# A change to a kernel

A Trainium2 kernel in Tile. Each change is traced through the code before it is run; then its result is given, and at the end why.

## The inputs

From the reference program:

~~~python
D_MODEL = 1024
BATCH = 1
SEQ = 512
DEPTH = 2
CHUNK = 64
Q_BLOCK = 128
PLE_DIM = 256
RMS_EPS = 1e-6
SB_HEADS = 8
SB_HEAD_DIM = 64
SB_WIDTH = SB_HEADS * SB_HEAD_DIM
DA_HEADS = 4
DA_HEAD_DIM = 64
DA_V_DIM = 2 * DA_HEAD_DIM
DA_QK_WIDTH = DA_HEADS * 2 * DA_HEAD_DIM
DA_WIDTH = DA_HEADS * DA_V_DIM
ROPE_THETA = 500000.0
ROPE_DIM = DA_HEAD_DIM // 4
N_GROUPS = 4
EXPERTS_PER_GROUP = 8
N_EXPERTS = N_GROUPS * EXPERTS_PER_GROUP
TOP_K = 2
EXPERT_HIDDEN = 256
MOE_BLOCK = 256
IN_SIZES = (SB_WIDTH, SB_WIDTH, SB_WIDTH, DA_QK_WIDTH, DA_QK_WIDTH, DA_WIDTH, D_MODEL, D_MODEL)
IN_WIDTH = sum(IN_SIZES)
IN_OFFSETS = tuple(int(o) for o in np.cumsum(IN_SIZES)[:-1])
kernel_name = "hybrid_stickbreak_diffattn_hmoe_block"
_drawn_inputs = setup_inputs
def setup_inputs(seed: int = 0) -> dict:
    key = jax.random.key(seed)
    ks = jax.random.split(key, 26)
    D = D_MODEL
    def nrm(k, shape, scale):
        return jax.random.normal(k, shape, jnp.float32) * scale
    def gain(k, shape):
        return 1.0 + 0.02 * jax.random.normal(k, shape, jnp.float32)
    offset = jax.random.randint(ks[2], (BATCH, 1), 0, 4096, dtype=jnp.int32)
    positions = (offset + jnp.arange(SEQ, dtype=jnp.int32)[None, :]).astype(jnp.int32)
    return {
        "x": nrm(ks[0], (BATCH, SEQ, D), 1.0),
        "p": nrm(ks[1], (DEPTH, BATCH, SEQ, PLE_DIM), 1.0),
        "positions": positions,
        "g_mix": gain(ks[3], (DEPTH, D)),
        "w_in": nrm(ks[4], (DEPTH, D, IN_WIDTH), D ** -0.5),
        "lam_q1": nrm(ks[5], (DEPTH, DA_HEAD_DIM), 0.1),
        "lam_k1": nrm(ks[6], (DEPTH, DA_HEAD_DIM), 0.1),
        "lam_q2": nrm(ks[7], (DEPTH, DA_HEAD_DIM), 0.1),
        "lam_k2": nrm(ks[8], (DEPTH, DA_HEAD_DIM), 0.1),
        "g_subln": gain(ks[9], (DEPTH, DA_V_DIM)),
        "w_br_a": nrm(ks[10], (DEPTH, SB_WIDTH, D), SB_WIDTH ** -0.5),
        "w_br_b": nrm(ks[11], (DEPTH, DA_WIDTH, D), DA_WIDTH ** -0.5),
        "w_o": nrm(ks[12], (DEPTH, D, D), D ** -0.5),
        "g_ffn": gain(ks[13], (DEPTH, D)),
        "w_router_group": nrm(ks[14], (DEPTH, D, N_GROUPS), D ** -0.5),
        "b_router_group": nrm(ks[15], (DEPTH, N_GROUPS), 0.01),
        "w_router_expert": nrm(ks[16], (DEPTH, D, N_EXPERTS), D ** -0.5),
        "b_router_expert": nrm(ks[17], (DEPTH, N_EXPERTS), 0.01),
        "w_exp_gate": nrm(ks[18], (DEPTH, N_EXPERTS, D, EXPERT_HIDDEN), D ** -0.5),
        "w_exp_up": nrm(ks[19], (DEPTH, N_EXPERTS, D, EXPERT_HIDDEN), D ** -0.5),
        "w_exp_down": nrm(ks[20], (DEPTH, N_EXPERTS, EXPERT_HIDDEN, D), EXPERT_HIDDEN ** -0.5),
        "g_ple": gain(ks[21], (DEPTH, D)),
        "w_ple": nrm(ks[22], (DEPTH, PLE_DIM, D), PLE_DIM ** -0.5),
        "w_ple_gate": nrm(ks[23], (DEPTH, D, D), D ** -0.5),
        "g_final": gain(ks[24], (D,)),
    }
def setup_inputs(seed=0):
    import zlib
    import numpy as np
    out = dict(_drawn_inputs(seed))
    spreads = {}
    factors = {'b_router_group': 4.077, 'g_ple': 15.944, 'g_final': 8.113, 'b_router_expert': 2.849}
    for name, (base, spread) in spreads.items():
        noise = np.random.default_rng([zlib.crc32(name.encode()), seed]).standard_normal(out[name].shape)
        drawn = base * np.exp(spread * noise) if base else spread * noise
        out[name] = __import__('jax').numpy.asarray(drawn.astype(out[name].dtype))
    for name, factor in factors.items():
        out[name] = (out[name] * factor).astype(out[name].dtype)
    return out
~~~

## The kernel

This version passes the check below. Parts that the changes do not touch are left out, as marked.

~~~python
import math
from contextlib import ExitStack
import numpy as np
import concourse.bass as bass
import concourse.tile as tile
from concourse import mybir
from concourse.bass import ds
from concourse._compat import with_exitstack
F32 = mybir.dt.float32
F32R = mybir.dt.float32r
BF = mybir.dt.bfloat16
I32 = mybir.dt.int32
AF = mybir.ActivationFunctionType
OP = mybir.AluOpType
AX = mybir.AxisListType
PSUM = bass.MemoryType.PSUM
DRAM = bass.MemoryType.DRAM
L = 2
S = 512
D = 1024
NT = S // 128
KT = D // 128
EPS = 1e-6
NG = 4
EG = 8
NE = NG * EG
HID = 256
CAP = 64
NP = NE // 2
BIG = 2048.0
NEG = -1e30
INV_FREQ = [1.0, 0.1939227432012558, 0.03760603070259094, 0.007292664609849453,
            0.0014142135623842478, 0.00027424818836152554, 5.3182957344688475e-05,
            1.0313385246263351e-05]
PAIRED = [(0, 0), (0, 1), (1, 0), (1, 1), (0, 2), (1, 2), (0, 3), (1, 3)]
PARTS = [(0, 2), (2, 1), (3, 1)]
EXPERT_SLOTS = [0, 1, 2, 3, 15, 16, 11, 12, 10, 6, 17, 18, 5, 4, 9, 7, 8, 20]
# ... lines 38 to 44 stand in the diff
        self.hi, self.lo = hi, lo
    def __getitem__(self, key):
        return Pair(self.hi[key], self.lo[key])
@with_exitstack
def trunk(ctx: ExitStack, tc: tile.TileContext, a, out):
    nc = tc.nc
    const = ctx.enter_context(tc.tile_pool(name="const", bufs=1))
    base = -(-nc.sbuf_base // 64) * 64
    nc.alloc_sbuf_tensor("arena", [128, 19 * 2048], F32, align_bytes=64)
    taken = [0]
    ps = ctx.enter_context(tc.tile_pool(name="ps", bufs=1, space=PSUM))
    dram = ctx.enter_context(tc.tile_pool(name="dram", bufs=1, space=DRAM))
    td = dram.tile([S, D], F32, name="td")
    xd = dram.tile([S, D], F32, name="xd")
    ybuf = dram.tile([2 * S, D], F32, name="ybuf")
    odd = [False]
    places = [None]
    def at(i, shape, dt, name):
        taken[0] += 1
        return nc.alloc_sbuf_tensor_at(f"{name}{taken[0]}", shape, dt, offset=base + int(i * 8192)).ap()
    def place(i):
        if odd[0] and i < 4:
            return i + 15
        return i - 15 if odd[0] and 14 < i < 19 else i
    def slot(i, shape, dt, name):
        if i == 20:
            return places[0].tile(shape, dt, name=name, tag="s20", bufs=1)
        return at(place(i), shape, dt, name)
    def p_proj():
        return ps.tile([128, 512], F32, name="proj", tag="proj", bufs=2)
    banks_z, reader_z = [0], {}
    def p_z():
        banks_z[0] += 1
        return ps.tile([128, 512], F32, name="z", tag="z", bufs=4)
    def not_alone(first, other):
        if other is not None:
            tc.add_manual_dep(first.ins, other.ins.name,
                              mybir.DependencyInfo(mybir.DependencyClass.NoSync, mybir.DependencyReason.DATA),
                              reason="two products side by side")
    def p_av():
        return ps.tile([128, 512], F32, name="av", tag="av", bufs=2)
    def mm3(o, lhs, rhs, start, stop, **kw):
        nc.tensor.matmul(o, lhs.hi, rhs.hi, start=start, stop=False, **kw)
        nc.tensor.matmul(o, lhs.hi, rhs.lo, start=False, stop=False, **kw)
        return nc.tensor.matmul(o, lhs.lo, rhs.hi, start=False, stop=stop, **kw)
    def mm(o, lhs, rhs, n):
        for k in range(n):
            r = mm3(o, lhs(k), rhs(k), k == 0, k == n - 1)
        return r
    def warm(n):
        p = p_z()
        for i in range(n):
            last = nc.tensor.matmul(p, onesb, onesb[:, None, :].to_broadcast([128, 4, 128]), start=True, stop=True)
        return last
    def f(ap):
        return ap.bitcast(F32)
    split_lo = [None]
    def split(src, dst, scale=None, eng=nc.vector):
        if scale is None:
            r = nc.scalar.activation(dst.hi, src, AF.Copy)
            split_lo[0] = eng.tensor_tensor(dst.lo, src, f(dst.hi), op=OP.subtract)
        else:
            r = nc.scalar.activation(dst.hi, src, AF.Copy, scale=scale)
            split_lo[0] = nc.vector.scalar_tensor_tensor(dst.lo, src, scale, f(dst.hi), op0=OP.mult, op1=OP.subtract)
        return r
    def sigmoid(dst, src):
        nc.scalar.activation(dst, src, AF.Abs)
        nc.scalar.activation(dst, dst, AF.Exp, scale=-1.0)
        nc.scalar.activation(dst, dst, AF.Ln, bias=1.0)
        nc.vector.scalar_tensor_tensor(dst, src, 0.0, dst, op0=OP.min, op1=OP.subtract)
        return nc.scalar.activation(dst, dst, AF.Exp)
    nc.scalar.preload_act_table_set("natural_log_exp_and_others")
    tmpc = ExitStack()
    temp = tmpc.enter_context(tc.tile_pool(name="temp", bufs=1, side="right"))
    ident = const.tile([128, 128], F32, name="ident")
    nc.vector.memset(ident, 0.0)
    nc.gpsimd.affine_select(ident, ident, pattern=[[1, 128]], compare_op=OP.not_equal, fill=1.0,
                            base=0, channel_multiplier=-1)
    identb = const.tile([128, 128], BF, name="identb")
    nc.vector.tensor_copy(identb, ident)
    scr = temp.tile([128, 128], F32, name="scr")
    nc.vector.memset(scr, -1.0)
    negones = const.tile([128, 128], F32R, name="negones")
    nc.vector.tensor_copy(negones, scr)
    scr2 = temp.tile([128, 128], F32, name="scr2")
    nc.gpsimd.affine_select(scr2, scr, pattern=[[-1, 128]], compare_op=OP.is_ge, fill=0.0,
                            base=0, channel_multiplier=1)
    negtri = const.tile([128, 128], F32R, name="negtri")
    nc.vector.tensor_copy(negtri, scr2)
    ones = temp.tile([128, 128], F32, name="ones")
    nc.vector.memset(ones, 1.0)
    onesb = const.tile([128, 128], BF, name="onesb")
    nc.vector.memset(onesb, 1.0)
    later = temp.tile([128, 128], F32, name="later")
    nc.gpsimd.affine_select(later, ones, pattern=[[1, 128]], compare_op=OP.is_gt, fill=0.0,
                            base=0, channel_multiplier=-1)
    laterb = const.tile([128, 128], BF, name="laterb")
    nc.vector.tensor_copy(laterb, later)
    maskb = const.tile([128, 128], BF, name="maskb")
    nc.vector.tensor_scalar(maskb, later, -1.0, -NEG, op0=OP.add, op1=OP.mult)
    qrow = const.tile([128, 128], BF, name="qrow")
    nc.vector.memset(qrow, 0.0)
    nc.vector.memset(qrow[0:1, :64], 1.0)
    krow = const.tile([128, 128], BF, name="krow")
    nc.vector.memset(krow, 0.0)
    nc.vector.memset(krow[0:1, 64:], NEG)
    zrow = const.tile([1, NT * (NG + NE)], BF, name="zrow")
    nc.vector.memset(zrow, 0.0)
    mhalf = const.tile([128, 1], F32, name="mhalf")
    nc.vector.memset(mhalf, -0.5)
    epsc = const.tile([128, 1], F32, name="epsc")
    nc.vector.memset(epsc, EPS)
    iota32 = const.tile([128, NE], F32, name="iota32")
    nc.gpsimd.iota(iota32, pattern=[[1, NE]], base=0, channel_multiplier=0,
                   allow_small_or_imprecise_dtypes=True)
    iotas = const.tile([128, CAP + 1], F32, name="iotarow")
    nc.gpsimd.iota(iotas, pattern=[[1, CAP + 1]], base=0, channel_multiplier=0,
                   allow_small_or_imprecise_dtypes=True)
# ... lines 163 to 169 left out
    gb = const.tile([128, D], F32, name="gb")
    gcol = const.tile([128, 2, KT], F32, name="gcol")
    rs = const.tile([128, NT], F32, name="rs")
    cos = const.tile([128, NT, 8], F32, name="cos")
    sin = const.tile([128, NT, 8], F32, name="sin")
    def rotary(temp, after):
        posi = temp.tile([128, NT], I32, name="posi")
        nc.sync.dma_start(posi, a["pos"])
        with tc.issue_after(after.ins):
            angles(temp, posi)
    def angles(temp, posi):
# ... lines 181 to 201 left out
        with tc.issue_after(last_sin.ins):
            nc.scalar.preload_act_table_set("natural_log_exp_and_others")
    neglam = const.tile([128, L], F32, name="neglam")
    def lambdas():
        nc.sync.dma_start(rb, a["rb"])
        nc.sync.dma_start(sub, a["subln"])
        wide = npool.tile([128, D], F32, name="wide", tag="xs", bufs=2)
# ... lines 209 to 217 left out
        nc.scalar.activation(lsum, lsum, AF.Exp)
        nc.vector.tensor_tensor(neglam, lsum[:, :, 1], lsum[:, :, 0], op=OP.subtract)
# ... lines 220 to 225 left out
    def norm(src, gain):
        pool = npool
        ss = pool.tile([128, 1], F32, name="ss", tag="ss", bufs=4)
        xs = pool.tile([128, D], F32, name="xs", tag="xs", bufs=2)
        nc.scalar.activation(xs, src, AF.Square, accum_out=ss)
        r = pool.tile([128, 1], F32, name="r", tag="r", bufs=4)
        nc.scalar.activation(r, ss, AF.Ln, scale=1.0 / D, bias=epsc[:, 0:1])
        nc.scalar.activation(r, r, AF.Exp, scale=-0.5)
        normed[0] = nc.vector.scalar_tensor_tensor(xs, src, r, gain, op0=OP.mult, op1=OP.mult)
# ... lines 235 to 248 left out
    def turn_in(xs, hT, t):
        for h, p in transposed(xs):
            split(p, hT.t[h][:, :, t * 128:(t + 1) * 128])
    class Stream:
        def __init__(self, srcs, raws, his=(7, 8), pieces=1, first=(), eng=nc.vector, pool=(), depth=None, quick=()):
            self.pool, self.pooled = pool, None
            self.eng = eng
            self.first = first
            self.srcs, self.raw, self.low, self.done, self.i = srcs, {}, {}, {}, 0
            self.raws, self.his, self.pieces = raws, his, pieces
# ... lines 259 to 261 left out
        def load(self, i, eng=nc.sync, parts=1):
            if i < len(self.srcs) and i not in self.raw:
                src, shape = self.srcs[i][:2]
                s = self.raws[i % len(self.raws)]
                self.raw[i] = slot(s, list(shape), F32, "raw")
                self.low[i] = None if s == 20 else slot(s, list(shape), F32R, "wlo")
                for c in range(parts):
                    n = shape[1] // parts
                    self.loaded = eng.dma_start(self.raw[i][:, c * n:(c + 1) * n], src[:, c * n:(c + 1) * n])
        def apart(self, r, lows, low):
            for o in lows:
                tc.declare_no_dep(r.ins, o.ins, reason="other bytes of the chunk")
                tc.declare_no_dep(low.ins, o.ins, reason="other bytes of the chunk")
            lows.append(low)
        def split(self, i, part=None, one=None):
            if part == "lo":
                w, raw = self.done[i], self.raw[i]
                n = raw.shape[1] // self.pieces
                lows = []
                for c in range(self.pieces):
                    c = slice(c * n, (c + 1) * n)
                    if one is None:
                        r = nc.gpsimd.tensor_tensor(w.lo[:, c], raw[:, c], f(w.hi[:, c]), op=OP.subtract)
                    else:
                        r = nc.vector.scalar_tensor_tensor(w.lo[:, c], raw[:, c], one, f(w.hi[:, c]),
                                                           op0=OP.mult, op1=OP.subtract)
                    self.apart(r, lows, r)
            elif i < len(self.srcs) and i not in self.done:
                self.load(i)
                shape = list(self.srcs[i][1])
                j = self.nsplit % len(self.his)
                self.nsplit += 1
                hi = self.first[i] if i < len(self.first) else self.his[j]
                w = Pair(slot(hi, shape, F32R, "whi"), self.low[i])
                n = max(1, shape[1] // (4 if i < len(self.first) else self.pieces))
                lows = []
                for c in range(shape[1] // n):
                    eng = nc.gpsimd if (i % 3, c) in self.pool else nc.vector if (i, c) in self.quick else self.eng
                    c = slice(c * n, (c + 1) * n)
                    if part == "hi":
                        nc.scalar.activation(w.hi[:, c], self.raw[i][:, c], AF.Copy)
                    elif len(self.srcs[i]) > 2:
                        self.hi = split(self.raw[i][:, c], w[:, c], self.srcs[i][2][:, c])
                        self.apart(self.hi, lows, split_lo[0])
                    else:
                        self.hi = split(self.raw[i][:, c], w[:, c], eng=nc.vector if i < len(self.first) else eng)
                        self.lo = split_lo[0]
                        self.apart(self.hi, lows, self.lo)
                self.done[i] = w
        def get(self, ahead=1):
            self.i += 1
            for j in range(ahead + 1):
                self.split(self.i - 1 + j)
            return self.done[self.i - 1]
        def ahead(self, less=0, split=False):
            if split:
                for j in range(len(self.his) - less):
                    self.split(self.i + j)
            for i in range(self.i, min(self.i + self.depth, len(self.srcs))):
                s = [self.raws[j % len(self.raws)] for j in range(i + 1)]
                if s[-1] in s[self.i - less:-1]:
                    break
                self.load(i)
    streams = [Stream([(a["win"][l, c], (128, KT, 256)) for c in range(20)]
                      + [(a["wo"][l, c], (128, KT, 256)) for c in range(4)], (5, 4, 9), pieces=2, first=(17, 15))
               for l in range(L)]
    for l in range(L):
# ... lines 329 to 335 stand in the diff
            warm(14)
            wk = first.enter_context(tc.tile_pool(name="first", bufs=1))
            xt = [wk.tile([128, D], F32, name=f"xt{t}") for t in range(NT)]
            for t in range(NT):
                nc.sync.dma_start(xt[t], a["x"][t * 128:(t + 1) * 128, :])
                if t == 0:
                    nc.sync.dma_start(gb, a["gains"][0])
                if t < 2:
                    ws1.load(t, parts=2 - t)
            for t in range(NT):
                turn_in(norm(xt[t], gb), hT, t)
            first.close()
        work = ctx.enter_context(ExitStack())
        wk = work.enter_context(tc.tile_pool(name=f"att{l}", bufs=1))
        split_at = [None]
        turn_n = {}
        def quarter(i, n, shape, name, dt=F32):
            turn_n[name] = turn_n.get(name, -1) + 1
            k = turn_n[name] % (n * len(i))
            return at(place(i[k // n]) + k % n / n, shape, dt, name)
        def values(s):
            v = slot(s, [128, NT, 512], F32, "v")
            ws = [ws1.get(), ws1.get(0)]
            for c, t in PAIRED:
                w = ws[c]
                p = (p_av if c else p_proj)()[:, :256]
                mm(p, lambda k: hT(k, t * 128, (t + 1) * 128), lambda k: w[:, k], KT)
                split_at[0] = nc.scalar.activation(v[:, t, c * 256:(c + 1) * 256], p, AF.Copy)
                if t == NT - 1:
                    ws1.ahead(1 - c, c == 0)
            return v
        class Heads:
            def __init__(self, s, i):
                u = at(place(s) + i / 2, [128, 2, 512], F32, "qk")
                self.q, self.k = u[:, 0], u[:, 1]
            def set(self, j, p):
                if j:
                    return nc.vector.tensor_copy(self.k, p)
                return nc.scalar.activation(self.q, p, AF.Copy, scale=0.125)
            def scores(self, os, left, right, keys_left):
                x, y = (self.k, self.q) if keys_left else (self.q, self.k)
                with tc.high_priority(offset=tc.cur_priority - 10):
                    for b, o in enumerate(os):
                        r = slice(64 * b, 64 * b + 64)
# ... lines 380 to 383 left out
        def sb_qk(i):
            u = Heads(17 + i // 2, i % 2)
            w = ws1.get()
            for j in range(2):
                p = p_proj()
                mm(p, lambda k: w[:, k, j * 128:(j + 1) * 128], lambda k: hT(k), KT)
# ... lines 390 to 392 left out
        def sb_pair(qk, v, yT, pair, between=None):
# ... lines 394 to 396 left out
            for kb in range(NT - 1, -1, -1):
# ... lines 398 to 404 left out
                for b, z in enumerate(zs):
                    lt = wk.tile([128, 512], F32, name="lt", tag="lt", bufs=3)[:, :n]
                    nc.scalar.activation(lt, z, AF.Abs)
                    nc.scalar.activation(lt, lt, AF.Exp, scale=-1.0)
                    nc.scalar.activation(lt, lt, AF.Ln, bias=1.0)
# ... lines 410 to 420 left out
                    nc.vector.tensor_tensor(sp[:, 1], lt, f(sp[:, 0]), op=OP.subtract)
# ... lines 422 to 430 left out
                for b, z in enumerate(zs):
                    w = quarter((10,), 4, [128, 512], "w")[:, :n]
                    exp = reader_z[zi + b] = nc.scalar.activation(w, z, AF.Exp)
# ... lines 434 to 444 left out
            split(av, yT[:, pair, :])
# ... lines 446 to 450 left out
        units = [sb_qk(0), sb_qk(1)]
        if l == 0:
            zero = slot(13, [128, D], F32, "zero")
# ... lines 454 to 456 left out
        for pair in range(4):
            sb_pair(units[pair], v, yaT, pair, (lambda: units.append(sb_qk(len(units)))) if 0 < pair < 3 else None)
        def da_tokens(tm, w, ts):
            for t in ts:
                p = p_proj()[:, :256]
                mm(p, lambda k: hT(k, t * 128, (t + 1) * 128), lambda k: w[:, k], KT)
                nc.scalar.activation(tm[:, t], p.rearrange("p (g d) -> p g d", g=4), AF.Copy)
        def da_rope(tm, t0, t1):
# ... lines 465 to 473 left out
            nc.vector.tensor_tensor(r1, ro[:, 0], ro[:, 1], op=OP.subtract)
# ... lines 475 to 487 left out
        def da_scores(qk, j):
# ... lines 489 to 498 left out
            for m in range(2):
                reader_z[zi + m] = nc.scalar.activation(e[:, m, :n], zs[m], AF.Exp, bias=mx[:, m:m + 1],
# ... lines 501 to 508 left out
        def da_turn(e, j, aT):
# ... lines 510 to 512 left out
            reader_z[banks_z[0]] = nc.scalar.activation(
                aT[:, :j + 1, j * 128:(j + 1) * 128], p[:, :128 * (j + 1)].rearrange("p (k n) -> p k n", n=128), AF.Copy)
# ... lines 515 to 518 left out
        def da_out(av, yT, h):
# ... lines 520 to 523 left out
            nc.scalar.activation(sq, m, AF.Ln, scale=-1.0 / 128, bias=epsc[:, 0:1])
            nc.scalar.activation(sq, sq, AF.Exp, scale=-0.5)
            nc.vector.scalar_tensor_tensor(sq, av, sub[:, l:l + 1], sq, op0=OP.mult, op1=OP.mult)
            split(sq, yT[:, h, :])
# ... lines 528 to 563 left out
        wk = work.enter_context(tc.tile_pool(name=f"mrg{l}", bufs=1))
# ... lines 565 to 567 left out
        for dt in range(KT):
# ... lines 569 to 571 left out
            for j in range(2):
                p = p_proj()
                mm(p, lambda k: w[:, k, j * 128:(j + 1) * 128], lambda k: hT(k), KT)
                sigmoid(sg[j], p)
            ws1.ahead()
            for j, (yT, nm) in enumerate(((yaT, "bra"), (ybT, "brb"))):
# ... lines 578 to 581 left out
                split(raw, br)
                p = p_av()
                mm(p, lambda k: br[:, k], lambda k: yT[:, k], 4)
                nc.vector.tensor_tensor(sg[j], sg[j], p, op=OP.mult)
            nc.vector.tensor_tensor(sg[0], sg[0], sg[1], op=OP.add)
            split(sg[0], mT[dt // 4][:, dt % 4])
        x = [slot(13 + h, [128, 2, D], F32, f"x{h}") for h in range(2)]
# ... lines 589 to 593 left out
        nc.sync.dma_start(gcol, a["gcol"][l])
        nc.vector.tensor_tensor(rw, rw, gcol[:, 0, :, None].to_broadcast([128, KT, NG + NE]), op=OP.mult)
# ... lines 596 to 599 left out
        wk = routing.enter_context(tc.tile_pool(name=f"route{l}", bufs=1))
        def wt(name, shape, dt=F32):
            return (keep if name in ("idx", "dst", "gm2", "cint", "fo", "rt", "gate", "cnts", "spl", "spi", "one64") else wk).tile(shape, dt, name=name)
# ... lines 603 to 614 left out
        pr = ps.tile([128, 512], F32, name="rank", tag="av", bufs=2)
        rk = pr[:, :(NT + 1) * NE].rearrange("p (t e) -> p t e", e=NE)
        pi = ps.tile([128, 512], F32, name="places", tag="av", bufs=2)[:, :NP]
# ... lines 618 to 622 left out
        def first_max(src, m, oh, t0, t1, groups, n, nm):
            shape = [128, t1 - t0, groups, n]
            nc.vector.tensor_reduce(m, src, axis=AX.X, op=OP.max)
            eq = again(nm, shape)
            nc.vector.tensor_tensor(eq, src, m[:, :, :, None].to_broadcast(shape), op=OP.is_equal)
# ... lines 628 to 634 left out
        def route(t0, t1):
# ... lines 636 to 656 left out
            for t in range(t0, t1):
                for b in range(2):
                    nc.vector.tensor_scalar(sel[:, t, b], iotanext, own[:, t, b:b + 1], rs[:, t:t + 1],
# ... lines 660 to 678 left out
        def part(t, i, cols=None):
# ... lines 680 to 683 left out
            first = 0 if spare else 1
            if i == first:
                xs[t] = (spare or npool).tile([128, D], F32, name="xs", tag="xs", bufs=4 if spare else 2)
            if i >= first:
                cs = slice(0 if i == first else c0 * 256, (c0 + n) * 256)
                nc.gpsimd.tensor_tensor(xs[t][:, cs], x[:, t][:, cs], gb[:, cs], op=OP.mult)
        def rstd(t):
            ss = wk.tile([128, 1], F32, name="ss", tag="ss", bufs=2)
            nc.vector.tensor_reduce(ss, ssq[:, t], axis=AX.X, op=OP.add)
            r = rs[:, t:t + 1]
            nc.scalar.activation(r, ss, AF.Ln, scale=1.0 / D, bias=epsc[:, 0:1])
            nc.scalar.activation(r, r, AF.Exp, scale=-0.5)
# ... lines 696 to 716 left out
        for half in range(2):
            ws = [ws1.get(), ws1.get(0)]
            for cc, t in PAIRED if half else [(c, t) for c in range(2) for t in range(NT)]:
                w, c = ws[cc], 2 * half + cc
                p = p_proj()[:, :256]
                mm(p, lambda k: mT[k // 4][:, k % 4, t * 128:(t + 1) * 128], lambda k: w[:, k], KT)
# ... lines 723 to 742 left out
                last_act = nc.scalar.activation(xs[t], xs[t], AF.Copy, scale=r)
                nc.vector.scalar_tensor_tensor(lg[:, t], plog[:, t], r, rb[:, l], op0=OP.mult, op1=OP.add)
                last_td = nc.scalar.dma_start(td[t * 128:(t + 1) * 128, :], xs[t])
                if t == NT - 1:
                    with tc.issue_after(last_logits.ins):
                        g0 = [p_proj() for h in range(2)]
# ... lines 749 to 754 left out
                if t == NT - 1:
                    for tt in range(NT):
                        last_count = nc.tensor.matmul(rk[:, NT], onesb, fob[:, tt], start=tt == 0, stop=tt == NT - 1)
                    with tc.issue_after(last_count.ins):
# ... lines 759 to 764 left out
        ring = [gb] + [npool.tile([128, D], F32, name="ring", tag="xs", bufs=2) for i in range(2)]
        units = list(range(SPILL_AT)) + [None] + list(range(SPILL_AT, NP))
# ... lines 767 to 770 left out
        def rows(dst, place, gone):
            pf = keep.tile(list(place.shape), F32, name="pf")
            nc.vector.tensor_scalar(pf, place, BIG, 0.0, op0=OP.add, op1=OP.max)
            nc.vector.tensor_copy(dst, pf)
# ... lines 775 to 778 left out
        dst = wt("dst", [128, NP], I32)
        rows(dst, pi, idx)
# ... lines 781 to 807 left out
        def where_of(e, ix):
            return (sidx[ix is dst][:, 0:1]) if e is None else ix[:, e:e + 1]
        curT = xgs.tile([128, 2, 4, 128], F32, name="gT0", tag="dhi", bufs=1)
        curT = [curT[:, h] for h in range(2)]
        nc.vector.tensor_tensor(curT[0], g0[0].rearrange("p (k n) -> p k n", k=4),
                                gcol[:, 0, :4, None].to_broadcast([128, 4, 128]), op=OP.mult)
        for k in range(4):
            nc.scalar.activation(curT[1][:, k], g0[1][:, k * 128:(k + 1) * 128], AF.Copy, scale=gcol[:, 0, 4 + k:5 + k])
        gs = [None, fetch(units[1])]
        gx = wt("gx", [128, NT, NG])
        nc.vector.tensor_tensor(gx, lg[:, :, :NG], gmx[:, :, None].to_broadcast([128, NT, NG]), op=OP.subtract)
        nc.scalar.activation(gx, gx, AF.Exp)
# ... lines 820 to 822 left out
        nc.vector.tensor_tensor(dm, top[:, 1], top[:, 0], op=OP.subtract)
# ... lines 824 to 826 left out
        nc.scalar.activation(m2, m2, AF.Exp)
# ... lines 828 to 833 left out
        def flat(src):
            return src.rearrange("o p k n -> (o p) k n")
# ... lines 836 to 842 left out
        class Chunks:
            def __init__(self):
                self.order, self.i, self.n = [], 0, 0
                for k, u in enumerate(units):
                    last = k == len(units) - 1
                    if last:
                        self.order += [(e, 2) for e, _ in sides(units[k - 1])]
# ... lines 850 to 852 left out
                    elif k:
                        self.order += [(e, 2) for e, _ in sides(units[k - 1])]
                self.slots = expert_slots(len(self.order))
                self.tiles = []
            def load(self, eng=nc.sync):
                e, part = self.order[self.n]
                w = slot(self.slots[self.n], [128, 2, D] if part == 2 else [128, 4, 512], F32, "raw")
                self.loaded = eng.dma_start(w, chunk(e, part))
                self.tiles.append(w)
                self.n += 1
            def ahead(self, most=999):
                while self.n < min(most, len(self.order)) and self.slots[self.n] not in self.slots[self.i:self.n]:
                    if self.order[self.n][0] is None and spill[0] is None:
                        break
                    self.load()
# ... lines 868 to 872 left out
        def spilled(pool):
# ... lines 874 to 882 left out
            nc.vector.tensor_tensor(bad, bad, sp, op=OP.subtract)
            return sp, bad
        def after():
# ... lines 886 to 892 left out
            nc.vector.tensor_tensor(gm2, gm2, gl2, op=OP.subtract)
# ... lines 894 to 909 left out
        def act(wk, p, n, bufs=2):
            sg = wk.tile([128, HID], F32, name="sgm", tag="sgm", bufs=bufs)[:n]
            sigmoid(sg, p[:, :HID])
# ... lines 913 to 916 left out
        with tc.If(rv > 1), tc.tile_pool(name=f"over{l}", bufs=1) as wk:
# ... lines 918 to 926 left out
            with tc.For_i(0, NE, 1) as ev:
# ... lines 928 to 934 left out
                for t in range(NT):
# ... lines 936 to 944 left out
                    p = p_proj()
# ... lines 946 to 952 left out
                    nc.scalar.activation(hid, pt[:, :256].rearrange("p (c n) -> p c n", c=2), AF.Copy)
# ... lines 954 to 962 left out
        wk = work2.enter_context(tc.tile_pool(name=f"exp{l}", bufs=1))
        ring.append(wk.tile([128, D], F32, name="ring"))
        def turn(g, n):
            gT = []
            for h in range(2):
                gT.append(wk.tile([128, 4, 128], F32, name="gT", tag="gT", bufs=4)[:, :, :n])
# ... lines 969 to 972 left out
                src = p[:, :4 * n].rearrange("p (k n) -> p k n", k=4)
                if h:
                    nc.vector.tensor_copy(gT[h], src)
                else:
                    nc.scalar.activation(gT[h], src, AF.Copy)
            return gT
        def up(u, gT):
            p = p_proj()[:len_of(u), :]
            for h in range(2):
                ws = [we.get() for _ in sides(u)]
                for k in range(4):
                    for (_, r), w in zip(sides(u), ws):
                        first = h + k + r == 0 and whole[0]
                        with tc.issue_after(whole[0]) if first else ExitStack():
                            nc.tensor.matmul(p[r:r + CAP], gT[h][:, k, r:r + CAP], w[:, k], start=h + k == 0,
                                             stop=h + k == 4, tile_position=(0, r), skip_group_check=True)
                we.ahead()
            whole[0] = None
            return act(wk, p, len_of(u))
        def down(u, sg):
            n = len_of(u)
            ws = [we.get() for _ in sides(u)]
            pt = p_z()
            for c in range(2):
                nc.tensor.transpose(pt[:, c * n:(c + 1) * n], sg[:, c * 128:(c + 1) * 128], ident[:n, :n])
            hid = wk.tile([128, 2, 128], F32, name="hid", tag="hid", bufs=2)[:, :, :n]
            nc.scalar.activation(hid, pt[:, :2 * n].rearrange("p (c n) -> p c n", c=2), AF.Copy)
            for h in range(2):
                py = p_z()[:n, :]
                for c in range(2):
                    for (_, r), w in zip(sides(u), ws):
                        halves[0] = nc.tensor.matmul(py[r:r + CAP], hid[:, c, r:r + CAP], w[:, c, h * 512:(h + 1) * 512],
                                                     start=c == 0, stop=c == 1, tile_position=(0, r),
                                                     skip_group_check=True).ins
                yield py
            we.ahead()
        def finish(u, sg):
            y = row_place()[:len_of(u)]
            for h, py in enumerate(down(u, sg)):
                if h:
                    nc.vector.tensor_copy(y[:, 512:], py)
                else:
                    nc.scalar.activation(y[:, :512], py, AF.Copy)
            nc.gpsimd.indirect_dma_start(
                out=ybuf, out_offset=bass.IndirectOffsetOnAxis(ap=where_of(u, dst), axis=0), in_=y, in_offset=None,
                bounds_check=2 * S - 1, oob_is_err=False)
        pp = [None, None]
        halves, whole = [None], [None]
        def ple_rows():
            for t in range(NT):
                p = p_z()
                for k in range(2):
# ... lines 1025 to 1050 stand in the diff
                break
            if i:
                nxtT = turn(gs[i + 1][0], len_of(units[i + 1]))
            sg = up(u, curT)
            if not i:
                after()
                spill[0] = nc.values_load(spi[0:1, 0:1], engines=(mybir.EngineType.SP,), min_val=0, max_val=NE - 1)
                nxtT = turn(gs[1][0], len_of(units[1]))
# ... lines 1059 to 1066 stand in the diff
        token = wk.tile([128, 1], F32, name="token")
# ... lines 1068 to 1081 stand in the diff
        gT = Halves([15, 16, 17, 18], "gT")
        stored(0)
# ... lines 1084 to 1091 stand in the diff
            for h in range(2):
                p = p_z()
                for c in range(2):
                    nc.tensor.matmul(p, which[:, t * 128:(t + 1) * 128], y[:, c, h * 512:(h + 1) * 512],
                                     start=c == 0, stop=c == 1)
                xc = x[:, t][:, h * 512:(h + 1) * 512]
                nc.vector.scalar_tensor_tensor(xc, p, gl[:, t:t + 1], xc, op0=OP.mult, op1=OP.add)
            ss = npool.tile([128, 1], F32, name="ss", tag="ss", bufs=4)
            nc.scalar.activation(ygs[t][:, 0], x[:, t], AF.Square, accum_out=ss)
# ... lines 1101 to 1107 stand in the diff
            odd[0] = not odd[0]
            streams[l + 1].load(0, nc.gpsimd)
            odd[0] = not odd[0]
        work2.close()
        work.close()
        work = ctx.enter_context(ExitStack())
        wk = work.enter_context(tc.tile_pool(name=f"ple{l}", bufs=1))
        ssq = wk.tile([128, NT, 3], F32, name="ssq2")
        nc.vector.memset(ssq, 0.0)
        xs, spare = {}, wk
        for half in range(2):
            ws = [ws2.get(), ws2.get(0)]
            if half:
                if l + 1 < L:
                    odd[0] = not odd[0]
                    for i in range(2):
                        streams[l + 1].split(i)
                    odd[0] = not odd[0]
            banks = {}
            for cc, t in PAIRED:
                w, c = ws[cc], 2 * half + cc
                wide = not half or t < NT - 1
                if cc == 0 or not wide:
                    banks[t] = (p_av if (t + (cc and not wide)) % 2 else p_proj)()
                mm(banks[t][:, cc * 256:(cc + 1) * 256], lambda k: gT(k, t * 128, (t + 1) * 128), lambda k: w[:, k], KT)
                if t == NT - 1 and not half:
                    ws2.ahead(1 - cc, cc == 0)
                    if cc and l + 1 < L:
                        odd[0] = not odd[0]
                        streams[l + 1].load(1, nc.gpsimd)
                        odd[0] = not odd[0]
                if wide and cc == 0:
# ... lines 1140 to 1155 stand in the diff
                    part(t, 0 if not half else c0 - 1, (c0, n // 256))
                if c == 3:
                    r = rstd(t)
                    rows = slice(t * 128, (t + 1) * 128)
                    if l + 1 < L:
                        nc.sync.dma_start(xd[rows, :], x[:, t])
                    for h in range(2):
                        half_row = xs[t][:, h * 512:(h + 1) * 512]
                        if h:
                            nc.vector.tensor_scalar(half_row, half_row, r, None, op0=OP.mult)
                        else:
                            nc.scalar.activation(half_row, half_row, AF.Copy, scale=r)
                        if l + 1 == L:
                            nc.sync.dma_start(out[rows, h * 512:(h + 1) * 512], half_row)
                    if l + 1 < L:
                        turn_in(xs[t], gT, t)
        hT = gT
        work.close()
class XTile:
    def __init__(self, halves):
        self.h = halves
    def __getitem__(self, key):
        t = key[1]
        return self.h[t // 2][:, t % 2]
def _layout(i):
    c = np.ascontiguousarray
    def cols(w, n):
        l, k, m = w.shape
        return w.reshape(l, k // 128, 128, m // n, n).transpose(0, 3, 2, 1, 4)
    w = np.asarray(i["w_in"])
    sq, sk, sv, dq, dk, dv = (w[:, :, j * 512:(j + 1) * 512] for j in range(6))
    ga, gb = w[:, :, 3072:4096], w[:, :, 4096:5120]
    def inter(p, q, n):
        l, k, m = p.shape
        return np.stack([p.reshape(l, k, m // n, n), q.reshape(l, k, m // n, n)], 3).reshape(l, k, 2 * m)
    win = np.concatenate([sv, inter(sq, sk, 128), dv, inter(dq, dk, 128), inter(ga, gb, 128)], 2)
    wg, wu = np.asarray(i["w_exp_gate"]), np.asarray(i["w_exp_up"])
    wgu = np.concatenate([wg, wu], 3).reshape(L, NE, 2, 4, 128, 2 * HID).transpose(0, 1, 2, 4, 3, 5)
    wdn = np.asarray(i["w_exp_down"]).reshape(L, NE, 2, 128, D).transpose(0, 1, 3, 2, 4)
    gains = np.stack([np.asarray(i[n])[l] for l in range(L) for n in ("g_mix", "g_ffn", "g_ple")]
                     + [np.asarray(i["g_final"])])
    gcol = np.stack([np.asarray(i[n]) for n in ("g_ffn", "g_ple")], 1)
    rw = np.concatenate([np.asarray(i["w_router_group"]), np.asarray(i["w_router_expert"])], 2)
    rb = np.concatenate([np.asarray(i["b_router_group"]), np.asarray(i["b_router_expert"])], 1)
    lam = np.stack([np.asarray(i[n]) for n in ("lam_q1", "lam_q2", "lam_k1", "lam_k2")], 1)
    return {
        "x": c(np.asarray(i["x"]).reshape(S, D)),
# ... lines 1203 to 1208 left out
        "wpg": c(cols(np.asarray(i["w_ple_gate"]), 256)),
        "wple": c(np.asarray(i["w_ple"]).reshape(L, 2, 128, D).transpose(0, 2, 1, 3)),
        "wgu": c(wgu),
        "wdn": c(wdn),
        "gains": c(np.broadcast_to(gains[:, None, :], (3 * L + 1, 128, D))),
        "subln": c(np.asarray(i["g_subln"]).T),
        "gcol": c(gcol.reshape(L, 2, KT, 128).transpose(0, 3, 1, 2)),
# ... lines 1216 to 1219 left out
def kernel(**inputs):
# ... lines 1221 to 1228 left out
    out = nc.dram_tensor("out_0_dram", (S, D), F32, kind="ExternalOutput").ap()
# ... lines 1230 to 1232 left out
    return r.results[0]["out_0_dram"].reshape(1, S, D)
~~~

## The check

Each version is built for the chip and then run in the instruction-level simulator with its race detector on. The run must end, and the outputs must be finite and agree with the reference within bounds. A version can fail by a data race, a semaphore race, a deadlock, NaN or inf, wrong values, a read of memory that it has not written, or a refusal by the build. The simulator fills memory that was never written with NaN and refuses most reads of bytes that still belong to an earlier tile. Tile gives a tile its slot at its first write; tiles of one tag take their slots in the order in which the code first writes them, while other ready work may be reordered; a deadlock over slots is found when the kernel is built. The race detector takes semaphore waits and drains, with what follows from them, as order. Queue order serves between TensorE's matmuls and transposes, except in the row-tile case below; on another engine it does not order a compute instruction's write after an earlier compute instruction's read, whatever the distance. It also counts as data races, when nothing orders them, two engines on one PSUM bank and 32-partition quadrant, reads included; two matmuls from different row tiles of one tiling mode into one bank and quadrant; and two Pool instructions in which different Q7 cores both read or both write the same 16 partitions, the cores being counted from each operand's start partition. A wait on an engine's compute instruction covers its earlier compute instructions. Most reads of SBUF or PSUM bytes last written under another tensor's name are refused, padding included.

## Change 1, to the kernel above

~~~diff
--- before.py
+++ after.py
@@ -38,7 +38,7 @@
 SPILL_AT = 8
 LATE_SLOTS = [3, 6, 4, 7, 8, 0, 1, 2, 20, 9, 15, 16, 17, 18]
 def expert_slots(n):
-    m = n - 3 * len(LATE_SLOTS)
+    m = n - 4 * len(LATE_SLOTS)
     return [EXPERT_SLOTS[k % len(EXPERT_SLOTS)] if k < m else LATE_SLOTS[(k - m) % len(LATE_SLOTS)] for k in range(n)]
 class Pair:
     def __init__(self, hi, lo):
@@ -329,7 +329,7 @@
         std = (128, KT, 256)
         odd[0] = l % 2 == 1
         ws1 = streams[l]
-        ws2 = Stream([(a["wple"][l], (128, 2, D))] + [(a["wpg"][l, c], std, gcol[:, 1]) for c in range(4)], (10, 6, 4, 9), his=(7, 8), pieces=8, first=(5,))
+        ws2 = Stream([(a["wple"][l], (128, 2, D))] + [(a["wpg"][l, c], std, gcol[:, 1]) for c in range(4)], (10, 6, 4, 10, 1), his=(7, 8, 7, 9, 8), pieces=8, first=(5,))
         if l == 0:
             hT = Halves([0, 1, 2, 3], "hT")
             first = ExitStack()
@@ -1025,26 +1025,25 @@
                     nc.tensor.transpose(p[:, k * 128:(k + 1) * 128], praw[:, t, k * 128:(k + 1) * 128], ident)
                 split(p[:, :256].rearrange("p (k n) -> p k n", k=2), pT[:, :, t * 128:(t + 1) * 128])
             ws2.get(0)
-        def ple_product(t):
+        def ple_product(t, h):
             wp = ws2.done[0]
-            if t % 2 == 0:
+            if t % 2 == 0 and not h:
                 pp[t // 2] = slot(11 + t // 2, [128, 2, D], F32, f"pp{t // 2}")
-            for h in range(2):
-                p = p_proj()
-                with tc.issue_after(halves[0]):
-                    whole[0] = mm(p, lambda k: pT[:, k, t * 128:(t + 1) * 128], lambda k: wp[:, k, h * 512:(h + 1) * 512], 2).ins
-                nc.scalar.activation(pp[t // 2][:, t % 2, h * 512:(h + 1) * 512], p, AF.Copy)
+            p = p_proj()
+            with tc.issue_after(halves[0]):
+                whole[0] = mm(p, lambda k: pT[:, k, t * 128:(t + 1) * 128], lambda k: wp[:, k, h * 512:(h + 1) * 512], 2).ins
+            nc.scalar.activation(pp[t // 2][:, t % 2, h * 512:(h + 1) * 512], p, AF.Copy)
         last = None
         for i, u in enumerate(units):
             if i + 2 < len(units):
                 gs.append(fetch(units[i + 2]))
-            if i == len(units) - 6:
+            if i == len(units) - 10:
                 praw = slot(12, [128, NT, 256], F32, "praw")
                 nc.sync.dma_start(praw, a["p"][l])
                 pT = xgs.tile([128, 2, 2, 512], F32R, name="pT", tag="dhi", bufs=1)
                 pT = Pair(pT[:, 0], pT[:, 1])
                 ws2.load(0)
-            if i == len(units) - 5:
+            if i == len(units) - 9:
                 ple_rows()
             if i == len(units) - 1:
                 finish(*last)
@@ -1059,8 +1058,9 @@
             if last:
                 finish(*last)
             last, curT = (u, sg), nxtT
-            if i >= len(units) - 5:
-                ple_product(i - len(units) + 5)
+            k = i - len(units) + 9
+            if k >= 0:
+                ple_product(k // 2, k % 2)
         which = wk.tile([128, 512], F32R, name="which", tag="gT", bufs=4)
         tokens = wk.tile([128, 512], F32, name="tokens", tag="gT", bufs=4)
         nc.gpsimd.iota(tokens, pattern=[[1, 512]], base=0, channel_multiplier=0, allow_small_or_imprecise_dtypes=True)
@@ -1068,14 +1068,12 @@
         nc.vector.tensor_copy(token, idx[:, u:u + 1])
         nc.vector.tensor_scalar(which, tokens, token, None, op0=OP.is_equal)
         ygs = []
+        for t in range(3):
+            ws2.load(t + 1)
         for t in range(NT):
             ygs.append(slot(t, [128, 2, D], F32, "yg"))
             nc.sync.dma_start(ygs[t], ybuf.rearrange("(i t p) d -> t p i d", i=2, p=128)[t])
-            if t < 2:
-                ws2.load(t + 1)
-        ws2.split(1)
         sg = up(u, curT)
-        ws2.split(2)
         def stored(t):
             for i in range(2):
                 nc.vector.scalar_tensor_tensor(x[:, t], ygs[t][:, i], gm2[:, i, t:t + 1], x[:, t], op0=OP.mult, op1=OP.add)
@@ -1084,8 +1082,8 @@
         y = slot(20, [128, 2, D], F32R, "y")
         for h, py in enumerate(down(u, sg)):
             split(py, Pair(y[:, 0, h * 512:(h + 1) * 512], y[:, 1, h * 512:(h + 1) * 512]))
-        ws2.load(3)
-        ws2.load(4)
+        ws2.split(1)
+        ws2.split(2)
         for t in range(NT):
             if t:
                 stored(t)
@@ -1101,7 +1099,13 @@
             r = rs[:, t:t + 1]
             nc.scalar.activation(r, ss, AF.Ln, scale=1.0 / D, bias=epsc[:, 0:1])
             nc.scalar.activation(r, r, AF.Exp, scale=-0.5)
-            turn_in(x[:, t], gT, t)
+            for h in range(2):
+                nc.scalar.activation(ygs[t][:, 1, h * 512:(h + 1) * 512], x[:, t][:, h * 512:(h + 1) * 512], AF.Copy,
+                                     scale=r)
+            turn_in(ygs[t][:, 1], gT, t)
+            if t == 1:
+                ws2.load(4)
+                ws2.split(3)
         work2.close()
         nc.sync.dma_start(gb, a["gains"][3 * l + 3])
         if l + 1 < L:
@@ -1140,16 +1144,9 @@
                     continue
                 c0, n = (2 * half, 512) if wide else (c, 256)
                 p = banks[t] if wide else banks[t][:, cc * 256:(cc + 1) * 256]
-                r = rs[:, t:t + 1]
                 with tc.high_priority() if not wide else ExitStack():
-                    s = wk.tile([128, 512], F32, name="ps", tag="ps", bufs=3)[:, :n]
-                    nc.scalar.activation(s, p, AF.Abs, scale=r)
-                    nc.scalar.activation(s, s, AF.Exp, scale=-1.0)
-                    nc.scalar.activation(s, s, AF.Ln, bias=1.0)
-                    z = wk.tile([128, 512], F32, name="pz", tag="pz", bufs=3)[:, :n]
-                    nc.vector.tensor_scalar(z, p, r, 0.0, op0=OP.mult, op1=OP.min)
-                    nc.vector.tensor_tensor(s, z, s, op=OP.subtract)
-                    nc.scalar.activation(s, s, AF.Exp)
+                    s = wk.tile([128, 512], F32, name="ps", tag="ps", bufs=4)[:, :n]
+                    sigmoid(s, p)
                     cs = slice(c0 * 256, c0 * 256 + n)
                     nc.vector.tensor_tensor(s, s, pp[t // 2][:, t % 2, cs], op=OP.mult)
                     nc.vector.tensor_tensor(x[:, t][:, cs], x[:, t][:, cs], s, op=OP.add)
~~~

### Trace

1. Hunks in order.
- `expert_slots`: `m = n - 4 * len(LATE_SLOTS)`, so 56 late chunks instead of 42.
- `ws2`: raws `(10, 6, 4, 10, 1)`, his `(7, 8, 7, 9, 8)`.
- `ple_product(t, h)` does one half per call, on a `proj` bank and `pp` in slots 11/12.
- praw, pT and `ws2.load(0)` move to `len(units) - 10`; `ple_rows` moves to `- 9`.
- The product call becomes `k // 2, k % 2`.
- Loads 1 to 3 come before the ygs loads; splits 1 and 2 come after `down`.
- The row is scaled by r into `ygs[t][:, 1]` before `turn_in`; at t == 1, `load(4)` and `split(3)` are added.
- The gate uses `sigmoid(s, p)`; tag `pz` goes and `ps` has 4 bufs.

2. Chunk count. `units` has NP + 1 = 17 entries, with None at index 8. A pair takes four up chunks and two down chunks. The spill reads one expert, `spi[0:1, 0:1]`, so three chunks are taken for it; `sides` is among the left-out lines. n = 16*6 + 3 = 99, and m = 43. Chunks 43 to 98 are four whole cycles of 14, so the last cycle (85 to 98) stands on the same slots as with 42.

3. Does an early slot still hold a chunk when praw, wple or pp arrives? After i = 6, 7*4 + 6*2 = 40 chunks are consumed. Early chunks 40, 41, 42 lie at EXPERT_SLOTS indices 4, 5, 6, which are slots 15, 16, 11. Slot 12 (index 7) last held chunk 25, slot 10 (index 8) chunk 26, and slot 5 (index 12) chunk 30. praw into 12 and wple into 10 at i = 7 follow all their reads. Chunk 42 in slot 11 is read by `up` at i = 7 (chunks 40 to 43), and `pp[0]` is first written at i = 8. LATE_SLOTS holds none of 5, 10, 11, 12, so nothing returns there.

4. Can the loader stall at the changeover? Chunk 43 goes to slot 3, last held by chunk 39, which is the second down chunk at i = 6. `we.ahead()` after that `down` has `self.i` = 40 and `slots[40:43]` = 15, 16, 11, so 43 loads before `up(7)` wants it. Chunks 44 to 53 follow into free slots, and 54 (slot 15) stops until 40 is consumed. The None chunks begin at 46, and `spill[0]` is set at i = 0. No cycle arises.

5. Products. k = i - 8. At i = 8 it is 0: (0, 0). At i = 12 it is 4: (2, 0), which creates `pp[1]` in slot 12, where praw was read in `ple_rows` at i = 8. At i = 15 it is 7: (3, 1). i = 16 breaks first. All eight halves are written, and each `pp` handle is made only under `t % 2 == 0 and not h`. `halves[0]` is set by the `finish` of the same trip, so `issue_after` never gets None. `whole[0]` leaves one edge from the next `up` to the product; the product follows `halves`, earlier work, so no circle forms.

6. pT takes tag `dhi`, bufs=1, earlier. The printed prior tenant is `gT0`, read by `up` at i = 0. pT is first written at i = 8, so the slot is free by the printed lines.

7. ws2 slots. Item 0: raw and lo 10, hi `first[0]` = 5, nsplit becomes 1. Item 1: raw 6, hi `his[1]` = 8. Item 2: raw 4, hi 7. Item 3: raw 10, hi 9. Item 4: raw 1, hi 8. Does load(3) overwrite wple's lo in slot 10 too early? It is written in program order after product (3, 1), the last reader, and Tile orders accesses to these arena tensors that share bytes, so the DMA waits for those matmuls. Slot 6 held chunk 86 and slot 4 chunk 87, both consumed at i = 15. Slot 8 held chunk 89 and slot 7 chunk 88, likewise gone by the break.

8. Slot 9 for item 3's hi: chunk 94 was there. The final unit's up reads 93 to 96 before `split(3)`. Slot 20's chunk 93 is also read in that `up`, before y is written. Closed.

9. Slot 1 for item 4 is also ygs[1]. `load(4)` stands after `turn_in(ygs[1][:, 1], ...)`, so its transposes come first and the DMA waits on them. With odd set, `place(1)` = 16 while gT's 15 to 18 become 0 to 3; the mapping stays one-to-one, so gT is not hit.

10. `ahead` takes its trip count from `len(self.his)`, now 5. At t = 3, cc = 0: `ws2.ahead(1, True)` runs j = 0..3 from self.i = 3, so split(3) is already done, split(4) runs, and 5 and 6 fail `i < len(self.srcs)`. Is slot 8 free for item 4's hi? PAIRED puts (0, 3) as the last product with `ws[0]` = item 1, issued before `ahead`. Item 2 (slots 7, 4) is still needed at (1, 3) and is untouched. At cc = 1 the next layer's load(1) goes to slot 4, after item 2's final product. Its split targets, 17 and 15 under the flipped place, are physical 2 and 0 for l = 0, not 1. Slot 5 for its load(0) held wple's hi, finished with the products.

11. The scaled row. `ygs[t][:, 1]` is [128, D], loaded by DMA, read by `stored(t)`, then both 512-halves are rewritten by ScalarE under the same name before the transposes read them. The Square goes to `[:, 0]`. Scale r is a [128, 1] operand, which the Trainium skill's ScalarE page allows. No byte is unread-before-written.

12. Values. Before, gT held raw x and the gate applied r to p; now r is in gT, and p already holds the scaled product. `sigmoid` gives exp(min(p, 0) - ln(1 + exp(-|p|))), the same function. Its `scalar_tensor_tensor` takes p from PSUM and dst from SBUF, one PSUM tensor, within the limit that the Trainium skill's PSUM page gives. `rs` is later rewritten by `rstd` with no reader of the old value left in the gate.

13. Space and pools. Tags `ps` and `pz` took 3 + 3 tiles of 2 KiB; now 4. Every arena slot is inside the 19. Gate banks come in the same order. The weight pieces' `apart` edges still name disjoint columns.

14. Forecast. No fault is met on the printed lines. The riskiest access is `ws2` item 4 into slot 1 with its hi in slot 8, split early by the longer `his`; PAIRED's (0, 3) before `ahead` and `load(4)` after `turn_in` at t == 1 close it. Residual doubt rests on the left-out `sides`, `get` and `dhi` users. The version is expected to pass.

Verdict before the run: it passes the check (chance of passing: 85 in 100).

### Result

The version passed the check.

## Why change 1 passed

A near version read memory that it had not written, or went out of bounds:

~~~text
RuntimeError: Attempt to read data for sbuf tensor raw273_6084 (id: 699) accessed memory that's potentially conflicting with
  - whi275_6299 (line 65, id: 711)
~~~

From that version to this one (the hunks that bear on the fault; 4 others are left out):

~~~diff
--- before.py
+++ after.py
@@ -332,5 +330,5 @@
         odd[0] = l % 2 == 1
         ws1 = streams[l]
-        ws2 = Stream([(a["wple"][l], (128, 2, D))] + [(a["wpg"][l, c], std, gcol[:, 1]) for c in range(4)], (10, 6, 4, 10, 9), his=(7, 8, 7, 5, 8), pieces=8, first=(5,))
+        ws2 = Stream([(a["wple"][l], (128, 2, D))] + [(a["wpg"][l, c], std, gcol[:, 1]) for c in range(4)], (10, 6, 4, 10, 1), his=(7, 8, 7, 9, 8), pieces=8, first=(5,))
         if l == 0:
             hT = Halves([0, 1, 2, 3], "hT")
@@ -1103,5 +1100,11 @@
             nc.scalar.activation(r, ss, AF.Ln, scale=1.0 / D, bias=epsc[:, 0:1])
             nc.scalar.activation(r, r, AF.Exp, scale=-0.5)
-            turn_in(x[:, t], gT, t)
+            for h in range(2):
+                nc.scalar.activation(ygs[t][:, 1, h * 512:(h + 1) * 512], x[:, t][:, h * 512:(h + 1) * 512], AF.Copy,
+                                     scale=r)
+            turn_in(ygs[t][:, 1], gT, t)
+            if t == 1:
+                ws2.load(4)
+                ws2.split(3)
         work2.close()
         nc.sync.dma_start(gb, a["gains"][3 * l + 3])
~~~

The pass holds because no `ws2` tile is written over a next-layer chunk that is still to be read. The easiest place to break it is slot 5. `streams` has raws `(5, 4, 9)`, so after the token loop `streams[l + 1].load(0, nc.gpsimd)` fills slot 5, and `streams[l + 1].split(i)` reads it only at the start of half 1.

`nsplit` gives `ws2` item 0 the `first` slot 5, then items 1 to 4 take `his[1]` to `his[4]`. The near version's `(7, 8, 7, 5, 8)` puts item 3's hi in slot 5. There `ahead(1 - cc, cc == 0)` first splits item 3 at t = 3 of half 0, after that load. The later split of the next layer's chunk then reads `raw273_6084` where `whi275_6299` was written. The message names the tensors, not the slot; raw 273, wlo 274, whi 275 is just the order in which `load(0)` and then `split(3)` name them.

Now `his=(7, 8, 7, 9, 8)` sends that hi to slot 9. Half 1 splits only next-layer chunks 0 and 1, whose raws are 5 and 4. Item 4's raw moves from 9 to 1, and `ws2.load(4)` follows `turn_in` at t = 1, the last read of `ygs[1]`. The rule, from the check: most reads of SBUF or PSUM bytes last written under another tensor's name are refused.

The trace in hindsight. The forecast was right. Step 10 decided it: slot 5 held only wple's hi before `load(0)`, and step 7 lists item 3's hi in 9, not 5. Step 8 tests slot 9 only against chunk 94; the next layer's raw 2, also slot 9, went untested.

Step 4 is false at "Chunks 44 to 53 follow into free slots, and 54 (slot 15) stops". Slot 15 is index 10 of `LATE_SLOTS`, so chunk 53 takes it and 54 takes slot 16; loading runs 44 to 52 and stops at 53. The absence of a cycle stands.

Step 2 rested partly on left-out lines (`sides`); step 14's doubt on those is settled for the simulator. Chip behaviour: not run.

To carry over. When a prefetching stream is given new slots, compare every slot in its raw and hi lists with the next stream's raws, over the whole span from that stream's load to its split, not only with the previous tenant.
